# A change to a kernel

A Trainium2 kernel in Tile. Each change is traced through the code before it is run; then its result is given, and at the end why.

## The inputs

From the reference program:

~~~python
D_MODEL = 1024
BATCH = 1
SEQ = 1024
DEPTH = 1
N_META = 16
D_MIX = D_MODEL
EPS = 1e-6
DIFF_HEADS = 4
DIFF_QK_DIM = 64
DIFF_V_DIM = 2 * DIFF_QK_DIM
DIFF_WIDTH = DIFF_HEADS * DIFF_V_DIM
ATTN_BLOCK = 128
REL_BUCKETS = 32
REL_MAX_DIST = 128
HGRN_HEADS = 4
HGRN_EXPAND = 128
HGRN_WIDTH = D_MIX - DIFF_WIDTH
HGRN_HEAD_V = HGRN_WIDTH // HGRN_HEADS
HGRN_KDIM = HGRN_HEADS * HGRN_EXPAND
HGRN_CHUNK = 16
COL_SIZES = [DIFF_HEADS * 2 * DIFF_QK_DIM,
             DIFF_HEADS * 2 * DIFF_QK_DIM,
             DIFF_WIDTH,
             HGRN_KDIM,
             HGRN_KDIM,
             HGRN_WIDTH,
             HGRN_WIDTH]
IN_COLS = sum(COL_SIZES)
SPLITS = [int(s) for s in np.cumsum(COL_SIZES)[:-1]]
D_FF = 2816
CONV_WIDTH = 3
kernel_name = "hymba_diffattn_hgrn2_convffn_layer"
_drawn_inputs = setup_inputs
def setup_inputs(seed: int = 0) -> dict:
    key = jax.random.key(seed)
    ks = jax.random.split(key, 17)
    f32 = jnp.float32
    def nrm(k, shape, s):
        return jax.random.normal(k, shape, f32) * s
    def gain(k, shape):
        return 1.0 + 0.02 * jax.random.normal(k, shape, f32)
    return {
        "x": nrm(ks[0], (BATCH, SEQ, D_MODEL), 1.0),
        "meta_tokens": nrm(ks[1], (N_META, D_MODEL), 1.0),
        "rel_bias_table": nrm(ks[2], (REL_BUCKETS, DIFF_HEADS), 0.5),
        "hgrn_lb_logits": nrm(ks[3], (DEPTH + 1, HGRN_KDIM), 0.1),
        "ln_mix_pre": gain(ks[4], (DEPTH, D_MODEL)),
        "ln_mix_post": gain(ks[5], (DEPTH, D_MODEL)),
        "w_in": nrm(ks[6], (DEPTH, D_MODEL, IN_COLS), D_MODEL ** -0.5),
        "diff_lambda": nrm(ks[7], (DEPTH, 4, DIFF_QK_DIM), 0.1),
        "diff_subln": gain(ks[8], (DEPTH, DIFF_V_DIM)),
        "hgrn_gnorm": gain(ks[9], (DEPTH, HGRN_HEAD_V)),
        "w_out": nrm(ks[10], (DEPTH, D_MIX, D_MODEL), D_MIX ** -0.5),
        "ln_ffn_pre": gain(ks[11], (DEPTH, D_MODEL)),
        "ln_ffn_post": gain(ks[12], (DEPTH, D_MODEL)),
        "w_ffn_up": nrm(ks[13], (DEPTH, D_MODEL, 2 * D_FF), D_MODEL ** -0.5),
        "ffn_conv_w": nrm(ks[14], (DEPTH, CONV_WIDTH, 2 * D_FF), CONV_WIDTH ** -0.5),
        "ffn_conv_b": nrm(ks[15], (DEPTH, 2 * D_FF), 0.01),
        "w_ffn_down": nrm(ks[16], (DEPTH, D_FF, D_MODEL), D_FF ** -0.5),
    }
def setup_inputs(seed=0):
    import zlib
    import numpy as np
    out = dict(_drawn_inputs(seed))
    spreads = {}
    factors = {'ln_mix_post': 3.299,
     'diff_subln': 4.154,
     'hgrn_gnorm': 5.17,
     'ln_ffn_pre': 3.39,
     'ln_ffn_post': 4.999,
     'ffn_conv_b': 6.939}
    for name, (base, spread) in spreads.items():
        noise = np.random.default_rng([zlib.crc32(name.encode()), seed]).standard_normal(out[name].shape)
        drawn = base * np.exp(spread * noise) if base else spread * noise
        out[name] = __import__('jax').numpy.asarray(drawn.astype(out[name].dtype))
    for name, factor in factors.items():
        out[name] = (out[name] * factor).astype(out[name].dtype)
    return out
~~~

## The kernel

This version passes the check below. Parts that the changes do not touch are left out, as marked.

~~~python
import math
from contextlib import ExitStack, nullcontext
import concourse.bass as bass
import concourse.tile as tile
from concourse import mybir
from concourse._compat import with_exitstack
from concourse.masks import make_identity
F32 = mybir.dt.float32
F32R = mybir.dt.float32r
U8 = mybir.dt.uint8
AF = mybir.ActivationFunctionType
ALU = mybir.AluOpType
AX = mybir.AxisListType
PSUM = bass.MemoryType.PSUM
P = 128
META = 16
SEQ = 1024
L = META + SEQ
D = 1024
KD = D // P
DFF = 2816
NF = DFF // P
HEADS = 4
NBLK = 9
EPS = 1e-6
BIG = 9.0e18
NEG = -3.0e38
GROUPS = [(0, 3), (3, 6), (6, 9)]
WN = [258, 256]
C0 = [0, 514]
FA, FH, FO = 840, 800, 740
def start(i):
    return 0 if i == 0 else META + P * (i - 1)
def rows(i):
    return META if i == 0 else P
class Ordered:
    def __init__(self, tc, engine, state):
        self.tc, self.engine, self.state = tc, engine, state
    def __getattr__(self, name):
        call = getattr(self.engine, name)
        def issue(*args, **kw):
            ins = call(*args, **kw)
            return self.tc.keep_in_program_order(ins) if self.state["ordered"] else ins
        return issue
def interleave(dense, sides, fill, lead=0):
    sides = list(sides)
    live = True
    def feed(budget):
        nonlocal live
        while live and budget > 0:
            c = next(dense, False)
            if c is False:
                live = False
            elif c is None:
                return
            else:
                budget -= c
    feed(lead)
    while sides:
        for s in list(sides):
            c = next(s, False)
            if c is False:
                sides.remove(s)
                continue
            feed(fill * (c or 1))
    feed(1e12)
@with_exitstack
def layer_kernel(ctx: ExitStack, tc: tile.TileContext, x, meta, table, lbl, gpre, gpost, win,
                 lamv, subln, gnorm, wout, gfpre, gfpost, wup, cw, cb, wdown, onehot, masks, out):
    nc = tc.nc
    state = {"ordered": False}
    V, A = Ordered(tc, nc.vector, state), Ordered(tc, nc.scalar, state)
    G = Ordered(tc, nc.gpsimd, state)
    T, SY = nc.tensor, nc.sync
    def pool(name, bufs, side="left", space=None):
        kw = {"side": side} if space is None else {"space": space}
        cm = tc.tile_pool(name=name, bufs=bufs, reuse_waits="tile", **kw)
        return cm, cm.__enter__()
    def close(*cms):
        for cm in cms:
            cm.__exit__(None, None, None)
# ... lines 82 to 88 left out
    def const(shape, name, dt=F32):
        return cp.tile(shape, dt, tag=name, name=name)
# ... lines 91 to 101 left out
    nlam = const([P, 1], "nlam")
    cwt = const([P, 2 * NF, 3], "cwt")
    cbt = const([P, 2 * NF], "cbt")
    m0 = const([P, 2, KD, 2], "m0", F32R)
    hsc = dp.tile([SEQ, D], F32, tag="hsc", name="hsc")
    gsc = dp.tile([DFF, SEQ], F32, tag="gsc", name="gsc")
    tsc = dp.tile([4, DFF // 2, 512], F32, tag="tsc", name="tsc")
    msc = dp.tile([NBLK, P, 2, KD * P], F32, tag="msc", name="msc")
    rsc = dp.tile([HEADS, P * 384], F32, tag="rsc", name="rsc")
    def ps_in(name):
        return pp.tile([P, 512], F32, tag="ip", name=name, bufs=deep["ip"])
    def ps_m(name):
        return pp.tile([P, 512], F32, tag="m", name=name, bufs=deep["m"])
    def ps_s(name):
        return pp.tile([P, 2, 512], F32, tag="S", name=name)
    def split(hi, lo, raw, eng=None, after=None):
        A.copy(hi, raw)
        with nullcontext() if after is None else tc.issue_after(after.ins):
            (eng or G).tensor_tensor(lo, raw, hi.bitcast(F32), op=ALU.subtract)
    def load_split(src, name, where=None, bufs=4):
        raw = wp.tile([P, 512], F32, tag="wr", name=f"wr_{name}", bufs=3)
        hi = (where or wp).tile([P, 512], F32R, tag="wh", name=f"wh_{name}", bufs=bufs)
        lo = (where or wp).tile([P, 512], F32R, tag="wl", name=f"wl_{name}", bufs=bufs)
        last_load.append(SY.dma_start(raw, src))
        split(hi, lo, raw)
        return hi, lo
    def rstd_of(dst, ss, n):
        A.activation(dst, ss, AF.Ln, bias=eps[: dst.shape[0]], scale=1.0 / n)
        A.activation(dst, dst, AF.Exp, scale=-0.5)
    mx_cm, mxp = pool("mix", 1)
    def long_tile(name):
        return mxp.tile([P, 8, WN[0]], F32, tag="X0", name=name).rearrange("p a c -> p (a c)")
    def parts_tile(name):
        return mxp.tile([P, 2, 384], F32R, tag="ms", name=f"ms{name}", bufs=2)
    def parts_store(k, b0, b1, m, off):
        n = b1 - b0
        for l in range(2):
            SY.dma_start(msc[b0:b1, :, l, P * k:P * k + P].rearrange("b p c -> p b c"),
                         m[:, l, off:off + P * n].bitcast(F32).rearrange("p (b c) -> p b c", c=P))
    ws_cm, wsp = pool("wdsums", 6)
    at_cm, atp = pool("at", 1)
    ahi = atp.tile([P, KD, L], F32R, tag="ahi", name="ahi")
    alo = atp.tile([P, KD, L], F32R, tag="alo", name="alo")
    last_load = []
    def down_sums():
        def load(k):
            with tc.issue_after(last_load[-1].ins):
                for nm, kk, half in (("11", k, 0), ("12", k, 1), ("22", k + NF // 2, 1), ("21", k + NF // 2, 0)):
                    b[nm] = wsp.tile([P, 512], F32, tag="wd", name=f"wd{nm}_{k}")
                    SY.dma_start(b[nm], wdown[P * kk: P * (kk + 1), 512 * half: 512 * (half + 1)])
        b = {}
        load(0)
        yield
        yield
        for k in range(NF // 2):
            for j, d, p_, q_ in ((0, "11", "12", "11"), (2, "12", "22", "12"), (1, "22", "22", "11"), (3, "21", "21", "22")):
                V.tensor_tensor(b[d], b[p_], b[q_], op=ALU.subtract)
                with tc.issue_after(last_load[-1].ins):
                    SY.dma_start(tsc[j][P * k: P * (k + 1)], b[d])
                yield
            if k + 1 < NF // 2:
                load(k + 1)
                yield
    wd_sums = down_sums()
    at_p_cm, ap_ = pool("attn", 1, "right")
    z_cm, zp = pool("pre", 2, "right")
    def load_m(m, name, where=None, bufs=4):
        return [load_split(win[m][:, 512 * c: 512 * (c + 1)], f"{name}_{c}", where, bufs) for c in range(2)]
    def proj_group(g, parts, name, evac):
        b0, b1 = GROUPS[g]
        t0, t1 = start(b0), start(b1 - 1) + P
        n = t1 - t0
        pt = ps_in(f"pi_{name}_{g}")
        for k in range(KD):
            yield from proj_step(pt[:, :n], parts, k, t0, t1, lambda: evac(g, b0, b1, t0, t1, pt[:, :n]))
    def proj_step(pt, parts, k, t0, t1, evac):
        cost = max(115.0, 0.42 * (t1 - t0))
        hi, lo = parts[k // 4]
        s = slice(P * (k % 4), P * (k % 4 + 1))
        T.matmul(pt, hi[:, s], ahi[:, k, t0:t1], start=(k == 0), stop=False)
        yield cost
        T.matmul(pt, hi[:, s], alo[:, k, t0:t1], start=False, stop=False)
        yield cost
        T.matmul(pt, lo[:, s], ahi[:, k, t0:t1], start=False, stop=(k == KD - 1))
        if k == KD - 1:
            evac()
        yield cost
    gb = zp.tile([P, D], F32, tag="gb", name="gb", bufs=1)
    ones = zp.tile([P, 384], F32, tag="rb", name="ones", bufs=1)[:1, :P]
    G.memset(ones, 1.0)
    xts, xss = {}, {}
    def spare_tile(tag):
        return mxp.tile([P, 8, WN[0]], F32, tag=tag, name=f"{tag}_in").rearrange("p a c -> p (a c)")
    def load_x(i, where=None):
        xts[i] = zp.tile([P, D], F32, tag="xt", name=f"xt{i}", bufs=3) if where is None else where
        SY.dma_start(xts[i][: rows(i)], meta if i == 0 else x[P * (i - 1): P * i, :])
    def pre_stat(i):
        r = rows(i)
        xss[i] = zp.tile([P, D], F32, tag="xs", name=f"xs{i}", bufs=3)
        ss = zp.tile([P, 1], F32, tag="ss", name=f"ss{i}", bufs=3)
        A.activation(xss[i][:r], xts[i][:r], AF.Square, accum_out=ss[:r])
        rstd_of(ss[:r], ss[:r], D)
        return ss
    def pre_scale(i, half, ss):
        r = rows(i)
        cs = slice(512 * half, 512 * half + 512)
        V.scalar_tensor_tensor(xss[i][:r, cs], xts[i][:r, cs], ss[:r], gb[:r, cs], ALU.mult, ALU.mult)
    def pre_turn(i, half, pt):
        r = rows(i)
        for j in range(4):
            k = 4 * half + j
            T.transpose(pt[:, j * r:(j + 1) * r], xss[i][:r, P * k: P * (k + 1)], ident[:r, :r])
        pv = pt[:, : 4 * r].rearrange("p (k t) -> p k t", k=4)
        return pv, slice(4 * half, 4 * half + 4), slice(start(i), start(i) + r)
    def pre_hi(pv, ks, s):
        return A.copy(ahi[:, ks, s], pv)
    def pre_lo(pv, ks, s):
        return V.tensor_tensor(alo[:, ks, s], pv, ahi[:, ks, s].bitcast(F32), op=ALU.subtract)
    def pre_block(i):
        with tc.issue_after(last_hi.ins):
            ss = pre_stat(i)
        for half in range(2):
            pre_scale(i, half, ss)
        outs = [pre_turn(i, half, ps_m(f"px{i}_{half}")) for half in range(2)]
        for out_ in outs:
            pre_hi(*out_)
        for out_ in outs:
            pre_lo(*out_)
        yield
    def smalls():
        lg = zp.tile([P, 2, HEADS], F32, tag="lg", name="lg", bufs=1)
# ... lines 233 to 238 left out
        lmx = zp.tile([P, HEADS], F32, tag="lmx", name="lmx", bufs=1)
        V.tensor_tensor(lmx, lg[:, 0], lg[:, 1], op=ALU.max)
        for l in range(2):
            V.tensor_tensor(lg[:, l], lg[:, l], lmx, op=ALU.subtract)
        A.activation(lg, lg, AF.Exp)
        V.tensor_tensor(lmx, lg[:, 0], lg[:, 1], op=ALU.add)
# ... lines 245 to 248 left out
    def bias_tables():
        lv = zp.tile([P, 4, 64], F32, tag="lv", name="lv", bufs=1)
        SY.dma_start(lv, lamv.to_broadcast([P, 256]))
        le = zp.tile([P, 2], F32, tag="le", name="le", bufs=1)
# ... lines 253 to 255 left out
        A.activation(le, le, AF.Exp)
        V.tensor_tensor(nlam, le[:, 1:2], le[:, 0:1], op=ALU.subtract)
        V.tensor_scalar(nlam, nlam, -(0.8 - 0.6 * math.exp(0.0)), None, ALU.add)
        oh = zp.tile([32, 384], F32, tag="oh", name="oh", bufs=1)
        SY.dma_start(oh, onehot)
        tb = zp.tile([32, HEADS], F32, tag="tb", name="tb", bufs=1)
        SY.dma_start(tb, table)
        tbb = zp.tile([32, HEADS, P], F32, tag="tbb", name="tbb", bufs=1)
        V.tensor_copy(tbb, tb.rearrange("b (h o) -> b h o", o=1).to_broadcast([32, HEADS, P]))
        for h in range(HEADS):
            pt = ps_m(f"pb{h}")
            T.matmul(pt[:, :384], tbb[:, h], oh, start=True, stop=True)
            rb = zp.tile([P, 384], F32, tag="rb", name=f"rb{h}", bufs=1)
            V.tensor_copy(rb, pt[:, :384])
            V.tensor_scalar(rb[:, :256], rb[:, :256], rb[:, 0:1], None, ALU.subtract)
            G.memset(rb[:, 256:], NEG)
            SY.dma_start(rsc[h].rearrange("(p c) -> p c", p=P), rb)
            yield
    def to_nat(dst, srcT, b0, b1, name):
        pt = ps_m(f"pn_{name}")
        j0 = max(b0, 1)
        off = start(j0) - start(b0)
        n = b1 - j0
        if b0 == 0:
            T.transpose(pt[:, 256:384], srcT[:, :P], ident)
        for j in range(n):
            T.transpose(pt[:, P * j: P * (j + 1)], srcT[:, off + P * j: off + P * (j + 1)], ident)
        if b0 == 0:
            A.copy(dst[:META, 0], pt[:META, 256:384])
        A.copy(dst[:, j0:b1], pt[:, : P * n].rearrange("p (j c) -> p j c", c=P))
    def sigmoid(dst, e, src):
        A.activation(e, src, AF.Exp, scale=-1.0)
        V.tensor_scalar(e, e, BIG, None, ALU.min)
        A.activation(e, e, AF.Ln, bias=one)
        A.activation(dst, e, AF.Exp, scale=-1.0)
    late = []
    carry = []
    halved = [None]
    def carried():
        tails = list(carry)
        carry.clear()
        return tails
    def hgrn_in(h):
        t = {
            "f": hp.tile([P, L], F32, tag="f", name=f"f{h}"),
            "kr": hp.tile([P, L], F32, tag="kr", name=f"kr{h}"),
            "vn": hp.tile([P, NBLK, P], F32, tag="vn", name=f"vn{h}"),
            "q": long_tile(f"hq{h}")[:, :L],
            "h": h,
        }
        G.memset(t["vn"][:, 0], 0.0)
        def ev_f(g, b0, b1, t0, t1, pt):
            fs = t["f"][:, t0:t1]
            sigmoid(fs, t["kr"][:, t0:t1], pt)
            A.activation(t["kr"][:, t0:t1], fs, AF.Identity, bias=omlb[:, h:h + 1], scale=nomlb[:, h:h + 1])
            A.activation(fs, fs, AF.Identity, bias=lb[:, h:h + 1], scale=omlb[:, h:h + 1])
        def ev_q(g, b0, b1, t0, t1, pt):
            A.mul(t["q"][:, t0:t1], pt, 128 ** -0.5)
        def ev_i(g, b0, b1, t0, t1, pt):
            ht = hp.tile([P, 384], F32, tag="ht", name=f"ht{h}_{g}", bufs=3)
            A.copy(ht[:, : t1 - t0], pt)
            late.append((t["vn"], ht, b0, b1, f"vh{h}_{g}"))
        def ev_g(g, b0, b1, t0, t1, pt):
            if g == 0:
                t["gate"] = hp.tile([P, L], F32, tag="gate", name=f"gate{h}")
            s = hp.tile([P, 384], F32, tag="sg", name=f"sg{h}_{g}")[:, : t1 - t0]
            sigmoid(s, s, pt)
            V.tensor_tensor(t["gate"][:, t0:t1], pt, s, op=ALU.mult)
        return t, [(16 + h, f"hf{h}", ev_f), (12 + h, f"hq{h}", ev_q), (20 + h, f"hi{h}", ev_i), (24 + h, f"hg{h}", ev_g)]
    def flush():
        while late:
            to_nat(*late.pop(0))
    def hgrn_head(t, done=None):
        h, f, kr, vn = t["h"], t["f"], t["kr"], t["vn"]
        big = range(1, NBLK)
        t1 = hp.tile([P, L // 2], F32, tag="tt", name=f"tt{h}")
        t2 = hp.tile([P, 384], F32, tag="ht", name=f"t2{h}", bufs=3)[:, : L // 4]
        tree = [f, t1, t2]
        a32 = hp.tile([P, 384], F32, tag="sg", name=f"a32{h}")[:, :256].rearrange("p (n c) -> p n c", n=8)
        def q(t0, t1_):
            return t["q"][:, t0:t1_]
        def halve(src, dst):
            pr = src.rearrange("p (b two) -> p b two", two=2)
            halved[0] = G.tensor_tensor(dst, pr[:, :, 0], pr[:, :, 1], op=ALU.mult)
        halve(f, t1)
        halve(t1, t2)
        def diag():
            pt = ps_m(f"pd{h}")
            for b in big:
                for g in range(4):
                    r0 = start(b) + 32 * g
                    T.matmul(pt[32 * g:32 * g + 32, 32 * (b - 1):32 * b], kr[:, r0:r0 + 32], q(r0, r0 + 32), start=True, stop=True)
            T.matmul(pt[:META, 256:272], kr[:, :META], q(0, META), start=True, stop=True)
            V.tensor_tensor(q(0, L), q(0, L), f, op=ALU.mult)
            V.tensor_tensor(a32, pt[:, :256].rearrange("p (n c) -> p n c", n=8),
                            ident32.rearrange("p (o c) -> p o c", o=1).to_broadcast([P, 8, 32]), op=ALU.mult)
            V.tensor_tensor(am[:META, 8, :META], pt[:META, 256:272], ident32[:META, :META], op=ALU.mult)
# ... lines 353 to 410 left out
        def chain(g):
# ... lines 412 to 414 left out
            kn = hp.tile([P, 3, P], F32, tag="ht", name=f"kn{nm}", bufs=3)
# ... lines 416 to 424 left out
            for c in range(nn):
                b = b0 + c
                ns = hp.tile([P, P], F32, tag="st", name=f"st{nm}_{c}", bufs=5)
# ... lines 428 to 461 left out
    def norm_tiles(nm):
        return (hp.tile([P, 3, P], F32, tag="on", name=f"on{nm}", bufs=2),
                hp.tile([P, 8], F32, tag="nss", name=f"nss{nm}", bufs=2))
    def normed(k, b0, src, on, ss, C, n, gain, nm, raw=None, gate=None):
# ... lines 466 to 474 left out
        W = start(b0 + n - 1) + rows(b0 + n - 1) - start(b0)
# ... lines 476 to 483 left out
        def halves(hi, lo, cols):
            A.copy(hi, raw[:, cols])
            V.tensor_tensor(lo, raw[:, cols], hi.bitcast(F32), op=ALU.subtract)
# ... lines 487 to 495 left out
    kl = [ap_.tile([P, L], F32R, tag=f"kl{m}", name=f"kl{m}") for m in range(2)]
    for m in range(2):
        G.memset(kl[m][64 * (1 - m): 64 * (2 - m)].bitcast(F32), 0.0)
    az = [ap_.tile([P, P], F32, tag=f"az{m}", name=f"az{m}") for m in range(2)]
    for m in range(2):
        G.memset(az[m], 0.0)
    def attn_in(h):
        qs = [ap_.tile([P, L], F32R, tag=f"q{m}", name=f"q{m}_{h}") for m in range(2)]
        ks = [ap_.tile([P, L], F32R, tag=f"k{m}", name=f"k{m}_{h}") for m in range(2)]
        vn = ap_.tile([P, NBLK, P], F32, tag="avn", name=f"avn{h}")
        G.memset(vn[:, 0], 0.0)
        rr = ap_.tile([P, 256], F32, tag="rr", name=f"rr{h}")
        own = [slice(0, 64), slice(64, 128)]
        oth = [slice(64, 128), slice(0, 64)]
        def ev_q(g, b0, b1, t0, t1, pt):
            for m in range(2):
                A.mul(qs[m][own[m], t0:t1], pt[own[m]], 0.125)
                V.scalar_tensor_tensor(qs[m][oth[m], t0:t1], pt[own[m]], 0.125, qs[m][own[m], t0:t1].bitcast(F32), ALU.mult, ALU.subtract)
        def ev_k(g, b0, b1, t0, t1, pt):
            for m in range(2):
                A.copy(ks[m][own[m], t0:t1], pt[own[m]])
                V.tensor_tensor(kl[m][own[m], t0:t1], pt[own[m]], ks[m][own[m], t0:t1].bitcast(F32), op=ALU.subtract)
                A.copy(ks[m][oth[m], t0:t1], pt[own[m]])
        def ev_v(g, b0, b1, t0, t1, pt):
            vt = ap_.tile([P, 384], F32, tag="vt", name=f"vt{h}_{g}", bufs=1)
            A.copy(vt[:, : t1 - t0], pt)
            late.append((vn, vt, b0, b1, f"va{h}_{g}"))
        return (qs, ks, vn, rr), [(h, f"dq{h}", ev_q), (4 + h, f"dk{h}", ev_k), (8 + h, f"dv{h}", ev_v)]
    def attn(h, tens):
# ... lines 525 to 527 left out
        def scores(i):
            r = rows(i)
            q0 = start(i)
            W = q0 + r
            nm = f"{h}_{i}"
            pb = ap_.tile([P, 2, L], F32, tag="pb", name=f"pb{nm}", bufs=2)
            st = ap_.tile([P, 12], F32, tag="st", name=f"ast{nm}", bufs=3)
# ... lines 535 to 537 left out
            def qk_mm(dst, m, c0, n):
                T.matmul(dst, qs[m][:, q0:q0 + P], ks[m][:, c0:c0 + n], start=True, stop=False)
                T.matmul(dst, qs[m][:, q0:q0 + P], kl[m][:, c0:c0 + n], start=False, stop=True)
            nmx, sm, rc = st[:r, 0:2], st[:r, 2:4], st[:r, 4:5]
            if W <= 512:
                S = ps_s(f"S{nm}")
# ... lines 544 to 550 left out
            else:
                for m in range(2):
                    S = ps_s(f"S{nm}_{m}")
                    hw = (W if W <= 912 else 528) // 2
                    for p_ in range(2):
                        qk_mm(S[:, p_, :hw], m, p_ * hw, hw)
                    mx = nmx[:, m:m + 1]
                    if W <= 912:
# ... lines 559 to 562 left out
                    else:
                        E = ps_m(f"E{nm}_{m}")
# ... lines 565 to 580 left out
        def values(i):
            r = rows(i)
            q0 = start(i)
            W = q0 + r
            nm = f"{h}_{i}"
            pb = pend.pop(i)
            pieces = [list(range(j, min(j + 4, i + 1))) for j in range(0, i + 1, 4)]
            ats = []
            for pi, blks in enumerate(pieces):
                pt = ps_m(f"pt{nm}_{pi}")
                at = ap_.tile([P, len(blks) if pi == 2 else 4, P], F32, tag=f"at{pi // 2}", name=f"at{nm}_{pi}", bufs=2 - pi // 2)
                for jj, j in enumerate(blks):
                    b = rows(j) if i == 0 else P
                    T.transpose(pt[:b, jj * r:(jj + 1) * r], pb[:r, 0, start(j):start(j) + b], ident[:r, :r])
                pv = pt.rearrange("p (j q) -> p j q", j=4)[:, :, :r] if r == P else None
                n0 = len(blks)
                if pi == 0:
                    A.copy(az[i % 2][:META, :r], pt[:META, :r])
                lo = 1 if pi == 0 else 0
                if n0 > lo:
                    (A.copy if pi % 2 else V.tensor_copy)(at[:, lo:n0], pv[:, lo:n0])
                ats.append(at)
                yield 0.8 if i < 4 else 0.6
            pend["ats"] = ats, pieces
        def apply(i):
            r = rows(i)
            q0 = start(i)
            W = q0 + r
            nm = f"{h}_{i}"
            ats, pieces = pend.pop("ats")
            if "tail" in pend and i != 1:
                yield from pend.pop("tail")
            po = ps_m(f"pa{nm}")
# ... lines 614 to 625 left out
            if i == 0 or i % 3 == 2:
                n = i - i0 + 1
                tail = normed(h, i0, on[:r, :n], on, ss, r, n, sub8, f"a{nm}")
                next(tail)
                pend["tail"] = tail
        yield from scores(0)
# ... lines 632 to 634 left out
        for i in range(NBLK):
            if i + 2 < NBLK:
                ahead = scores(i + 2)
                yield next(ahead)
            yield from apply(i)
            if i + 2 < NBLK:
# ... lines 641 to 643 left out
            if i + 1 < NBLK:
                yield from values(i + 1)
        carry.append(pend.pop("tail"))
    def dense(tiles, preload=None, side=iter(())):
        parts = preload
        for idx, (m, name, evac) in enumerate(tiles):
            if parts is None:
                parts = load_m(m, name)
            nxt = load_m(tiles[idx + 1][0], tiles[idx + 1][1]) if idx + 1 < len(tiles) else None
            for g in range(3):
                next(side, None)
                for step, c in enumerate(proj_group(g, parts, name, evac)):
                    if step == 8:
                        flush()
                    yield c
            parts = nxt
    t_a, tiles = attn_in(0)
    grow = zp.tile([P, D], F32, tag="xt", name="grow", bufs=3)[:1]
    SY.dma_start(grow, gpre)
# ... lines 663 to 666 left out
    def raw_tile(j, c):
        if 2 * j + c < 3 or (j, c) == (1, 0):
            return wp.tile([P, 512], F32, tag="wr", name=f"wr_{tiles[j][1]}_{c}", bufs=3)
        n = 2 * j + c - 3
        return spare[0][:, 512 * n: 512 * (n + 1)]
    raws, parts = {}, [[None, None] for _ in range(3)]
    def load_raw(j, c):
        raws[j, c] = raw_tile(j, c)
        SY.dma_start(raws[j, c], win[tiles[j][0]][:, 512 * c: 512 * (c + 1)])
    for c in range(2):
        for j in range(2):
# ... lines 678 to 683 left out
    def weights(j, c):
        hi = wp.tile([P, 512], F32R, tag="wh", name=f"wh_{tiles[j][1]}_{c}", bufs=4)
        lo = wp.tile([P, 512], F32R, tag="wl", name=f"wl_{tiles[j][1]}_{c}", bufs=4)
        (G.tensor_copy if j else A.copy)(hi, raws[j, c])
        G.tensor_tensor(lo, raws[j, c], hi.bitcast(F32), op=ALU.subtract)
        parts[j][c] = hi, lo
    state["ordered"] = True
# ... lines 691 to 693 left out
    for half in range(2):
# ... lines 695 to 705 left out
    def turn(i, half):
        turned[i, half] = pre_turn(i, half, banks0[i][half])
    for i in (1, 2):
        for half in range(2):
            pre_scale(i, half, stat[i])
    pre_scale(0, 1, stat[0])
    for i, half in ((0, 0), (1, 0), (1, 1), (2, 0), (2, 1), (0, 1)):
# ... lines 713 to 729 left out
    for half in range(2):
        pre_scale(3, half, stat[3])
    third = [ap_.tile([P, 4, 512], F32R, tag="pb", name=f"w3{c}", bufs=2) for c in range(2)]
    def far_block(i):
        ss = pre_stat(i)
        A.mul(xss[i], xts[i], ss)
        for half in range(2):
            cs = slice(512 * half, 512 * half + 512)
            G.tensor_tensor(xss[i][:, cs], xss[i][:, cs], gb[:, cs], op=ALU.mult)
# ... lines 739 to 741 left out
    def head0_first():
        g0 = GROUPS[0]
        t0, t1 = start(g0[0]), start(g0[1] - 1) + P
        n = t1 - t0
        pts = [ps_in(f"pi_{tiles[j][1]}_0")[:, :n] for j in range(2)]
        def part(j, half, w, a, first=False, last=False):
            for k in range(4 * half, 4 * half + 4):
                T.matmul(pts[j], parts[j][half][w][:, P * (k % 4): P * (k % 4 + 1)], a[:, k, t0:t1],
                         start=(first and k == 0), stop=(last and k == KD - 1))
                if last and k == KD - 1:
                    tiles[j][2](0, *g0, t0, t1, pts[j])
                yield 115
        yield from part(0, 0, 0, ahi, True)
# ... lines 755 to 773 left out
    def ahead_of(n):
        for _ in range(n):
            next(first_group)
    def block(i):
        outs = [pre_turn(i, half, ps_m(f"px{i}_{half}")) for half in range(2)]
        his = [pre_hi(*out_) for out_ in outs]
        los = [pre_lo(*out_) for out_ in outs]
        return his[-1], los[-1]
# ... lines 782 to 785 left out
    for c in range(2):
        G.tensor_tensor(third[c][:, 1], raws[2, c], third[c][:, 0].bitcast(F32), op=ALU.subtract)
        parts[2][c] = third[c][:, 0], third[c][:, 1]
    ahead_of(16)
# ... lines 790 to 794 left out
    def head0(g):
        for j, (m, name, evac) in enumerate(tiles):
            for step, c in enumerate(proj_group(g, parts[j], name, evac)):
                if step == 8:
                    flush()
                yield c
    def pre_blocks(bs):
        for i in bs:
            yield from pre_block(i)
    interleave(head0(1), [pre_blocks([6, 7, 8])], 3600, 1800)
    with tc.issue_after(last_lo.ins):
        smalls()
    interleave(head0(2), [bias_tables()], 2600)
    close(z_cm, p_cm)
    p_cm, pp = pool("ps", 2, space=PSUM)
    deep.update(ip=2, m=2)
    h_cm, hp = pool("hgrn", 1, "right")
    mask = hp.tile([P, 5, 16], U8, tag="mask", name="mask")
    SY.dma_start(mask, masks)
    ident32 = hp.tile([P, 32], F32, tag="ident32", name="ident32")
    V.tensor_reduce(ident32, ident.rearrange("p (g j) -> p j g", g=4), axis=AX.X, op=ALU.add)
    am = hp.tile([P, NBLK, P], F32, tag="am", name="am")
    G.memset(am, 0.0)
    for h in range(HEADS):
        t_h, tiles_h = hgrn_in(h)
        interleave(dense(tiles_h, None, wd_sums), [attn(h, t_a)] + carried(), FA, 1500)
        if h < HEADS - 1:
            t_a, tiles_a = attn_in(h + 1)
            interleave(dense(tiles_a, None, wd_sums), [hgrn_head(t_h)] + carried(), FH, 1500)
    close(at_cm)
    wo_cm, wop = pool("wo", 7)
    y_cm, yp = pool("y0", 1)
    ml_cm, mlp = pool("mixload", 1)
    y0 = yp.tile([P, NBLK, 512], F32, tag="y0", name="y0")
    ssy = yp.tile([P, NBLK, 4], F32, tag="ssy", name="ssy")
    gpo0 = yp.tile([P, 512], F32, tag="gpo0", name="gpo0")
    def load_wo(n):
        res = []
        for k in range(KD):
            raw = wp.tile([P, 512], F32, tag="wr", name=f"wor{n}_{k}", bufs=3)
            last_load.append(SY.dma_start(raw, wout[P * k: P * (k + 1), 512 * n: 512 * (n + 1)]))
            if n == 0 and k < 2:
                hi = wp.tile([P, 512], F32R, tag="wh", name=f"woh{n}_{k}", bufs=4)
                lo = wp.tile([P, 512], F32R, tag="wl", name=f"wol{n}_{k}", bufs=4)
            elif k < 5 if n == 0 else k > 5:
                hi, lo = (wsp.tile([P, 512], F32R, tag="wd", name=f"wo{x}{n}_{k}") for x in "hl")
            else:
                hi = wop.tile([P, 512], F32R, tag="woh", name=f"woh{n}_{k}")
                lo = wop.tile([P, 512], F32R, tag="wol", name=f"wol{n}_{k}")
            if k % 2 or (n == 0 and k):
                split(hi, lo, raw, V)
            else:
# ... lines 847 to 849 left out
    def tok(i):
        return (2, 14) if i == 0 else (P, start(i))
    def out_part(m, py, wo, ks, first, last):
        r = m.shape[-1]
        for k in ks:
            hi, lo = wo[k]
            mh, ml = m[:, 0, k], m[:, 1, k]
            T.matmul(py[:r], mh, hi, start=(first and k == ks[0]), stop=False)
            yield 216
            T.matmul(py[:r], mh, lo, start=False, stop=False)
            yield 216
            T.matmul(py[:r], ml, hi, start=False, stop=(last and k == ks[-1]))
            yield 216
    SLOTS = (("X1", "X2", "mp", "X1", "X2", "mp", "X1", "X2"), ("mp", "X1", "X2", "mp", "X1", "X2", "X1", "mp"))
    def block_tile(n, i):
        tag = SLOTS[n][i - 1]
        if tag == "mp":
            return mlp.tile([P, 2, KD, P], F32R, tag="mp", name=f"mp{n}_{i}")
        t = mxp.tile([P, 8, WN[0]], F32R, tag=tag, name=f"mp{n}_{i}")
        return t.rearrange("p a c -> p (a c)")[:, : 2 * KD * P].rearrange("p (l k t) -> p l k t", l=2, k=KD)
    def block_load(m, i, k0, k1):
        SY.dma_start(m[:, :, k0:k1].bitcast(F32).rearrange("p l k t -> p l (k t)"), msc[i][:, :, P * k0:P * k1])
    def first_load(i):
        blocks[i] = block_tile(0, i)
        block_load(blocks[i], i, 0, 4)
        block_load(blocks[i], i, 4, 7)
    def second_load(i):
        blocks[i] = block_tile(1, i)
        block_load(blocks[i], i, 0, 4)
        block_load(blocks[i], i, 4, 7 if i == 1 else 8)
# ... lines 880 to 882 left out
    wo0 = load_wo(0)
    wo0_loaded = last_load[-1]
    SY.dma_start(gpo0, gpost[:, :512].to_broadcast([P, 512]))
    def y0_gain(p):
        r = tok(p)[0]
        return G.tensor_tensor(y0[:r, p], y0[:r, p], gpo0[:r], op=ALU.mult)
    def out_last(p):
        r = tok(p)[0]
        py = ps_in(f"pz{p}")
        m = m0[:, :, KD - 1:] if p == 0 else k7(p)
        for _ in out_part(m, py, wo0[KD - 1:], range(1), True, True):
            pass
        V.tensor_tensor(y0[:r, p], y0[:r, p], py[:r], op=ALU.add)
        junk = qp.tile([P, 512], F32, tag="junk", name=f"jz{p}", bufs=1)
        A.activation(junk[:r], y0[:r, p], AF.Square, accum_out=ssy[:r, p, 0:1])
        A.activation(ssy[:r, p, 0:1], ssy[:r, p, 0:1], AF.Identity, bias=eps[:r], scale=1.0 / D)
        if p < 3:
            y0_gain(p)
    def out_first():
        pys = {}
        steps = [(1, 0), (2, 0), (1, 1), (2, 1), (1, 2), (2, 2)] + [(i, c) for i in range(3, NBLK) for c in range(3)]
        KS = (range(0, 2), range(2, 4), range(4, 7))
        for i, c in steps:
# ... lines 906 to 912 left out
            if c == 2:
                A.copy(y0[:, i], pys.pop(i))
            if i == 4 and c == 2:
                py = ps_in("py0_0")
                yield from out_part(m0, py, wo0, range(7), True, True)
                A.copy(y0[:2, 0], py[:2])
    interleave(out_first(), [hgrn_head(t_h, set())] + carried(), FO, 4200)
    close(h_cm, at_p_cm)
    sw_cm, swp = pool("sums", 1, "right")
# ... lines 922 to 924 left out
    for p in (1, 0):
        a_cm, a2p = pool(f"a2_{p}", 1, "right")
        a_cms.append(a_cm)
        at2.append(a2p.tile([P, KD, 2 * WN[p]], F32, tag=f"at2_{p}", name=f"at2_{p}"))
# ... lines 929 to 931 left out
    def load_raw4(ft):
        raws.clear()
        for nm, m, c in (("11", ft, 0), ("22", ft + NF, 1), ("21", ft + NF, 0), ("12", ft, 1)):
            raws[nm] = swp.tile([P, 512], F32, tag="ra", name=f"ra{ft}_{nm}", bufs=5)
            with tc.issue_after(wo0_loaded.ins):
                SY.dma_start(raws[nm], wup[m][:, 512 * c: 512 * (c + 1)])
    def w_sum(nm, a, b, op):
        sums[nm] = wp.tile([P, 512], F32, tag="wr", name=f"ws{nm}", bufs=3)
        G.tensor_tensor(sums[nm], a, b, op=op)
        return sums[nm]
    def prep(q):
        ft, j = divmod(q, 7)
        if ft >= NF or q in made:
            return
        if j == 0:
            load_raw4(ft)
            src = raws["11"]
            w_sum("1", raws["21"], raws["22"], ALU.add)
        elif j == 1:
            src = w_sum("2", sums["1"], raws["11"], ALU.subtract)
        elif j == 2:
            src = sums["1"]
        elif j == 3:
            src = w_sum("3", raws["11"], raws["21"], ALU.subtract)
        elif j == 4:
            src = raws["12"]
        elif j == 5:
            src = raws["22"]
        else:
            src = w_sum("4", raws["12"], sums["2"], ALU.subtract)
        where = swp if q % 2 else wp
        hi = where.tile([P, 512], F32R, tag="wh", name=f"uh{q}", bufs=4)
        lo = where.tile([P, 512], F32R, tag="wl", name=f"ul{q}", bufs=4)
        split(hi, lo, src, G if j % 2 == 0 and j else V)
        made[q] = (hi, lo)
    plain = {}
    def prep_plain():
        load_raw4(0)
        for j, nm in enumerate(("11", "12", "21", "22")):
            where = swp if j % 2 else wp
            hi = where.tile([P, 512], F32R, tag="wh", name=f"uh{nm}", bufs=4)
            lo = where.tile([P, 512], F32R, tag="wl", name=f"ul{nm}", bufs=4)
            split(hi, lo, raws[nm], G, halved[0])
            plain[nm] = (hi, lo)
    prep_plain()
    wo = load_wo(1)
    m7 = ep.tile([P, 8, 2, P], F32R, tag="e1", name="m7")
    for i in range(1, NBLK):
        SY.dma_start(m7[:, i - 1].bitcast(F32), msc[i][:, :, P * (KD - 1):])
    gpo = qp.tile([P, 512], F32, tag="gpo", name="gpo", bufs=1)
    SY.dma_start(gpo, gpost[:, 512:].to_broadcast([P, 512]))
    gfb = qp.tile([P, D], F32, tag="gfb", name="gfb", bufs=1)
    SY.dma_start(gfb, gfpre.to_broadcast([P, D]))
    a2t = {}
    def post(i, py):
        r, t0 = tok(i)
        xh = qp.tile([P, D], F32, tag="xh", name=f"xh{i}")
# ... lines 989 to 993 left out
        else:
            a2 = bp.tile([P, D], F32, tag="a2", name=f"a2_{i}", bufs=1)
        tmp = qp.tile([P, 512], F32, tag="tmp", name=f"tmp{i}", bufs=1)
        junk = qp.tile([P, 512], F32, tag="junk", name=f"junk{i}", bufs=1)
# ... lines 998 to 1018 left out
        for half in range(2):
# ... lines 1020 to 1031 left out
    def t_tiles(p, j, where, tag):
        if len(tag) == 1:
            both = where.tile([P, 8, WN[p]], F32R, tag=tag[0], name=f"t{p}_{j}")
            return both[:, 0:4], both[:, 4:8]
        both = where.tile([P, 8, int(tag[1])], F32R, tag=tag[0], name=f"t{p}_{j}")
        return both[:, 0:4, : WN[p]], both[:, 4:8, : WN[p]]
    def t_split(p, j, src, where, *tag):
        hi, lo = t_tiles(p, j, where, tag)
        A.copy(hi, src)
        V.tensor_tensor(lo, src, hi.bitcast(F32), op=ALU.subtract)
        tt[p][j] = (hi, lo)
    def quarter(p, j):
        n = WN[p]
        a, c = {0: (0, 0), 7: (0, n), 4: (4, 0), 6: (4, n)}[j]
        return at2[p][:, a:a + 4, c:c + n]
    def t_sums(p, where, last):
        b11, b12, b21, b22 = (quarter(p, j) for j in (0, 7, 4, 6))
        V.tensor_tensor(b11, b12, b11, op=ALU.subtract)
        V.tensor_tensor(b12, b22, b12, op=ALU.subtract)
        V.tensor_tensor(b22, b22, b11, op=ALU.subtract)
        t_split(p, 1, b22, where, f"t{p}_1")
        t_split(p, 2, b11, where, f"t{p}_2")
        t_split(p, 3, b12, where, f"t{p}_3")
        V.tensor_tensor(b21, b21, b22, op=ALU.subtract)
        t_split(p, 5, b21, *last)
    def run(*args):
        for _ in out_part(*args):
            pass
    def k7(i):
        return m7[:, i - 1:i].rearrange("p b l t -> p l b t")
    for i in range(1, NBLK):
        py = ps_s(f"py1_{i}")[:, 0]
# ... lines 1064 to 1100 left out
    def outputs(ft, p):
        return [xup.tile([P, 2 * WN[0]], F32, tag=t, name=f"{t}{ft}_{p}") for t in ("ug", "uu")]
    def conv(ft, p, side, u):
        m = ft + NF * side
        w = 2 * WN[p] - 2
        c = cv.tile([P, 514], F32, tag=f"c{side}", name=f"c{side}_{ft}_{p}", bufs=2 if side else 3)[:, :w]
        A.activation(c, u[:, 2:2 + w], AF.Identity, bias=cbt[:, m:m + 1], scale=cwt[:, m, 2:3])
        V.scalar_tensor_tensor(c, u[:, 1:1 + w], cwt[:, m, 1:2], c, ALU.mult, ALU.add)
        V.scalar_tensor_tensor(c, u[:, 0:w], cwt[:, m, 0:1], c, ALU.mult, ALU.add)
        return c
    def gated(ft, p, ug, uu):
        cg = conv(ft, p, 0, ug)
        A.activation(cg, cg, AF.Gelu_apprx_tanh)
        cu = conv(ft, p, 1, uu)
        G.tensor_tensor(cg, cg, cu, op=ALU.mult)
        SY.dma_start(gsc[P * ft: P * (ft + 1), C0[p]:C0[p] + 2 * WN[p] - 2], cg)
    def plain_unit(p, bank):
        n = WN[p]
        us = outputs(0, p)
        for col in range(2):
            for side in range(2):
                pt = bank(f"pq{p}_{col}{side}")[:, :n]
                for kh in range(2):
                    hi, lo = plain[f"{side + 1}{kh + 1}"]
                    th, tl = tt[p][(0, 4, 7, 6)[2 * col + kh]]
                    for k in range(4):
                        s = slice(P * k, P * (k + 1))
                        T.matmul(pt, hi[:, s], th[:, k], start=(kh + k == 0), stop=False)
                        T.matmul(pt, hi[:, s], tl[:, k], start=False, stop=False)
                        T.matmul(pt, lo[:, s], th[:, k], start=False, stop=(kh == 1 and k == 3))
                A.copy(us[side][:, col * n:(col + 1) * n], pt)
                yield
        gated(0, p, *us)
        yield
    def unit(ft, p, bank):
        n = WN[p]
        nm = f"{ft}_{p}"
        ug, uu = outputs(ft, p)
        x1, u2, u3 = (xup.tile([P, WN[0]], F32, tag=t, name=f"{t}_{nm}")[:, :n] for t in ("x1", "u2", "u3"))
        def mm(j, pt, first):
            hi, lo = made[7 * ft + j]
            th, tl = tt[p][j]
            for k in range(4):
                s = slice(P * k, P * (k + 1))
                T.matmul(pt, hi[:, s], th[:, k], start=(first and k == 0), stop=False, skip_group_check=True)
                T.matmul(pt, hi[:, s], tl[:, k], start=False, stop=False, skip_group_check=True)
                T.matmul(pt, lo[:, s], th[:, k], start=False, stop=(k == 3), skip_group_check=True)
        pa = bank(f"pa{nm}")[:, :n]
        mm(0, pa, True)
        A.copy(x1, pa)
        yield
        pb = bank(f"pb{nm}")[:, :n]
        mm(1, pb, True)
        marks[ft, p] = V.tensor_tensor(u2, pb, x1, op=ALU.add)
        yield
        pc = bank(f"pc{nm}")[:, :n]
        mm(2, pc, True)
        yield
        mm(3, pb, False)
        V.tensor_tensor(u3, pb, x1, op=ALU.add)
        V.tensor_tensor(uu[:, n:2 * n], pc, u3, op=ALU.add)
        yield
        mm(4, pa, False)
        A.copy(ug[:, :n], pa)
        yield
        mm(5, pb, False)
        V.tensor_tensor(uu[:, :n], pb, x1, op=ALU.add)
        yield
        mm(6, pc, False)
        V.tensor_tensor(ug[:, n:2 * n], pc, u2, op=ALU.add)
        gated(ft, p, ug, uu)
        yield
    free = [ps_in("pq0"), ps_in("pq1")]
    both = ps_s("pq2")
    free += [both[:, 0], both[:, 1]]
    p0 = plain_unit(0, lambda nm: free.pop(0))
    next(p0)
    trans(7)
    t_split(1, 0, quarter(1, 0), tp, "t1_0")
    t_split(1, 4, quarter(1, 4), tp, "t1_4")
    for _ in range(3):
        next(p0)
    trans(8)
    t_split(1, 7, quarter(1, 7), tp, "t1_5")
# ... lines 1185 to 1188 left out
    def ps_b(name):
        return p3.tile([P, 512], F32, tag="b", name=name)
    t2_cm, t2p = pool("tsplit2", 1)
    p1 = plain_unit(1, ps_b)
    for j in range(4):
        prep(7 + j)
        next(p1)
    t_sums(1, t2p, (tp, "t1_5"))
    close(a_cms.pop(), b_cm)
    v_cm, cv = pool("conv", 2, "right")
    dn_cm, dn = pool("down", 4, "right")
    next(p0)
    for j in range(4, 7):
        prep(7 + j)
    for ft in range(1, NF):
        units = [unit(ft, p, ps_b) for p in range(2)]
        for j in range(7):
            prep(7 * (ft + 1) + j)
            for u in units:
                next(u)
            if (ft, j) == (1, 1):
                with tc.issue_after(marks[1, 1].ins):
                    next(p1)
    close(t2_cm, t_cm, xu_cm, mx_cm)
    f_cm, fp = pool("fin", 1)
    NH, TAIL = NF // 2, 3
    ORDER = (1, 2, 5, 6, 3, 7, 4)
    keep = {nm: fp.tile([P, NH, 512], F32, tag=nm, name=nm) for nm in ("ga", "gb", "gc", "gs")}
    c11 = fp.tile([P, 4, 512], F32, tag="c11", name="c11")
    x5 = fp.tile([P, 4, 512], F32, tag="x5", name="x5")
    gfo = fp.tile([P, D], F32, tag="gfo", name="gfo")
    ssd = fp.tile([P, 8, 2], F32, tag="ssd", name="ssd")
    x1 = ep.tile([P, 4, 512], F32, tag="e0", name="x1")
    u2 = ep.tile([P, 4, 512], F32, tag="e1", name="u2")
    SY.dma_start(gfo, gfpost.to_broadcast([P, D]))
    def g_src(k, half):
        return gsc[P * k: P * (k + 1), 512 * half: 512 * (half + 1)]
    def g_in(k, half, nm):
        t = dn.tile([P, 512], F32, tag="gk", name=f"gi{nm}_{k}")
        SY.dma_start(t, g_src(k, half))
        return t
    def w_in(pr, k):
        t = swp.tile([P, 512], F32, tag="ra", name=f"wi{pr}_{k}", bufs=5)
        if pr in (5, 6, 7, 4):
            SY.dma_start(t, tsc[(5, 6, 7, 4).index(pr)][P * k: P * (k + 1)])
        else:
            kk, half = {1: (k, 0), 2: (k + NH, 0), 3: (k + NH, 1)}[pr]
            SY.dma_start(t, wdown[P * kk: P * (kk + 1), 512 * half: 512 * (half + 1)])
        return t
    def sums5(k):
        SY.dma_start(keep["gc"][:, k], g_src(k, 1))
        b = g_in(k + NH, 1, "5")
        V.tensor_tensor(keep["gs"][:, k], keep["gc"][:, k], b, op=ALU.add)
        SY.dma_start(keep["ga"][:, k], g_src(k, 0))
    def operands(pr, k):
# ... lines 1244 to 1251 left out
        elif pr == 6:
            V.tensor_tensor(gs, gs, ga, op=ALU.subtract)
            a = gs
        elif pr == 3:
            V.tensor_tensor(gb, gb, gs, op=ALU.subtract)
            a = gb
        elif pr == 7:
            V.tensor_tensor(ga, ga, gc, op=ALU.subtract)
            a = ga
        else:
            a = g_in(k + NH, 1, "4")
        b = w_in(pr, k)
        nm = f"{pr}_{k}"
        gh = dn.tile([P, 512], F32R, tag="gh", name=f"gh{nm}")
        gl = dn.tile([P, 512], F32R, tag="gl", name=f"gl{nm}")
        split(gh, gl, a, V)
        wh = wp.tile([P, 512], F32R, tag="wh", name=f"wh{nm}", bufs=4)
        wl = wp.tile([P, 512], F32R, tag="wl", name=f"wl{nm}", bufs=4)
# ... lines 1270 to 1276 left out
    def ahead(i):
        if i < len(steps):
            with tc.high_priority() if i == 0 else nullcontext():
                ready[i] = operands(*steps[i])
        for k in early.get(i, []):
            sums5(k)
    banks = {}
    def mms(i, m):
        pr, k = steps[i]
        gh, gl, wh, wl = ready[i]
        s = slice(P * m, P * (m + 1))
        py = banks[pr][m]
        T.matmul(py, gh[:, s], wh, start=(k == 0 and pr not in (3, 7)), stop=False, skip_group_check=True)
        T.matmul(py, gh[:, s], wl, start=False, stop=False, skip_group_check=True)
        T.matmul(py, gl[:, s], wh, start=False, stop=(k == NH - 1), skip_group_check=True)
    hhs = {}
    def squares(src, m, c):
        sq = fp.tile([P, 512], F32, tag="sq", name=f"sq{m}_{c}")
        A.activation(sq, src, AF.Square, accum_out=ssd[:, m, c:c + 1])
    def rstd(m, c):
        s_ = ssd[:, m, c:c + 1]
        A.activation(s_, s_, AF.Ln, bias=ssd[:, m, 1 - c:2 - c], scale=1.0 / D)
        A.activation(s_, s_, AF.Exp, scale=-0.5)
        return s_
    def as_bias(m, c):
        s_ = ssd[:, m, c:c + 1]
        A.activation(s_, s_, AF.Identity, bias=eps, scale=1.0 / D)
    def evac(pr, m, py):
# ... lines 1305 to 1315 left out
        elif pr == 3:
# ... lines 1317 to 1320 left out
            hh = fp.tile([P, D], F32, tag="hh", name=f"hh{m}", bufs=2)
# ... lines 1322 to 1347 left out
    LOOK = 3
    for i in range(LOOK):
        ahead(i)
    for i, (pr, k) in enumerate(steps):
        ahead(i + LOOK)
        if k == 0:
# ... lines 1354 to 1356 left out
            if pr == 4:
                hh4 = fp.tile([P, 4, D], F32, tag="gs", name="hh4")
# ... lines 1359 to 1372 left out
_NAMES = ["x", "meta", "table", "lbl", "gpre", "gpost", "win", "lamv", "subln", "gnorm", "wout",
# ... lines 1374 to 1376 left out
    def c(a):
        return np.ascontiguousarray(a)
# ... lines 1379 to 1412 left out
def kernel(**inputs):
# ... lines 1414 to 1419 left out
    for name in _NAMES:
        a = arrays[name]
        feed[f"in_{name}_dram"] = a
        args.append(nc.dram_tensor(f"in_{name}_dram", a.shape, mybir.dt.from_np(a.dtype), kind="ExternalInput").ap())
    args.append(nc.dram_tensor("out_0_dram", (SEQ, D), F32, kind="ExternalOutput").ap())
# ... lines 1425 to 1429 left out
~~~

## The check

Each version is built for the chip and then run in the instruction-level simulator with its race detector on. The run must end, and the outputs must be finite and agree with the reference within bounds. A version can fail by a data race, a semaphore race, a deadlock, NaN or inf, wrong values, a read of memory that it has not written, or a refusal by the build. The simulator fills memory that was never written with NaN and refuses most reads of bytes that still belong to an earlier tile. Tile gives a tile its slot at its first write; tiles of one tag take their slots in the order in which the code first writes them, while other ready work may be reordered; a deadlock over slots is found when the kernel is built. The race detector takes semaphore waits and drains, with what follows from them, as order. Queue order serves between TensorE's matmuls and transposes, except in the row-tile case below; on another engine it does not order a compute instruction's write after an earlier compute instruction's read, whatever the distance. It also counts as data races, when nothing orders them, two engines on one PSUM bank and 32-partition quadrant, reads included; two matmuls from different row tiles of one tiling mode into one bank and quadrant; and two Pool instructions in which different Q7 cores both read or both write the same 16 partitions, the cores being counted from each operand's start partition. A wait on an engine's compute instruction covers its earlier compute instructions. Most reads of SBUF or PSUM bytes last written under another tensor's name are refused, padding included.

## Change 1, to the kernel above

~~~diff
--- before.py
+++ after.py
@@ -143,26 +143,6 @@
     ahi = atp.tile([P, KD, L], F32R, tag="ahi", name="ahi")
     alo = atp.tile([P, KD, L], F32R, tag="alo", name="alo")
     last_load = []
-    def down_sums():
-        def load(k):
-            with tc.issue_after(last_load[-1].ins):
-                for nm, kk, half in (("11", k, 0), ("12", k, 1), ("22", k + NF // 2, 1), ("21", k + NF // 2, 0)):
-                    b[nm] = wsp.tile([P, 512], F32, tag="wd", name=f"wd{nm}_{k}")
-                    SY.dma_start(b[nm], wdown[P * kk: P * (kk + 1), 512 * half: 512 * (half + 1)])
-        b = {}
-        load(0)
-        yield
-        yield
-        for k in range(NF // 2):
-            for j, d, p_, q_ in ((0, "11", "12", "11"), (2, "12", "22", "12"), (1, "22", "22", "11"), (3, "21", "21", "22")):
-                V.tensor_tensor(b[d], b[p_], b[q_], op=ALU.subtract)
-                with tc.issue_after(last_load[-1].ins):
-                    SY.dma_start(tsc[j][P * k: P * (k + 1)], b[d])
-                yield
-            if k + 1 < NF // 2:
-                load(k + 1)
-                yield
-    wd_sums = down_sums()
     at_p_cm, ap_ = pool("attn", 1, "right")
     z_cm, zp = pool("pre", 2, "right")
     def load_m(m, name, where=None, bufs=4):
@@ -644,14 +624,13 @@
             if i + 1 < NBLK:
                 yield from values(i + 1)
         carry.append(pend.pop("tail"))
-    def dense(tiles, preload=None, side=iter(())):
+    def dense(tiles, preload=None):
         parts = preload
         for idx, (m, name, evac) in enumerate(tiles):
             if parts is None:
                 parts = load_m(m, name)
             nxt = load_m(tiles[idx + 1][0], tiles[idx + 1][1]) if idx + 1 < len(tiles) else None
             for g in range(3):
-                next(side, None)
                 for step, c in enumerate(proj_group(g, parts, name, evac)):
                     if step == 8:
                         flush()
@@ -817,10 +796,10 @@
     G.memset(am, 0.0)
     for h in range(HEADS):
         t_h, tiles_h = hgrn_in(h)
-        interleave(dense(tiles_h, None, wd_sums), [attn(h, t_a)] + carried(), FA, 1500)
+        interleave(dense(tiles_h), [attn(h, t_a)] + carried(), FA, 1500)
         if h < HEADS - 1:
             t_a, tiles_a = attn_in(h + 1)
-            interleave(dense(tiles_a, None, wd_sums), [hgrn_head(t_h)] + carried(), FH, 1500)
+            interleave(dense(tiles_a), [hgrn_head(t_h)] + carried(), FH, 1500)
     close(at_cm)
     wo_cm, wop = pool("wo", 7)
     y_cm, yp = pool("y0", 1)
@@ -1200,12 +1179,28 @@
     next(p0)
     for j in range(4, 7):
         prep(7 + j)
+    def down_sums(k):
+        b = {}
+        for nm, kk, half in (("11", k, 0), ("12", k, 1), ("22", k + NF // 2, 1), ("21", k + NF // 2, 0)):
+            b[nm] = dn.tile([P, 512], F32, tag="gk", name=f"wd{nm}_{k}")
+            SY.dma_start(b[nm], wdown[P * kk: P * (kk + 1), 512 * half: 512 * (half + 1)])
+        yield
+        for j, d, p_, q_ in ((0, "11", "12", "11"), (2, "12", "22", "12"), (1, "22", "22", "11"), (3, "21", "21", "22")):
+            V.tensor_tensor(b[d], b[p_], b[q_], op=ALU.subtract)
+            SY.dma_start(tsc[j][P * k: P * (k + 1)], b[d])
+            yield
+    def all_sums():
+        for k in range(NF // 2):
+            yield from down_sums(k)
+    wd_sums = all_sums()
     for ft in range(1, NF):
         units = [unit(ft, p, ps_b) for p in range(2)]
         for j in range(7):
             prep(7 * (ft + 1) + j)
             for u in units:
                 next(u)
+            if ft > 1 and j in (1, 3, 5):
+                next(wd_sums, None)
             if (ft, j) == (1, 1):
                 with tc.issue_after(marks[1, 1].ins):
                     next(p1)
~~~

### Trace

1. The diff, hunk by hunk.
 - Hunk 1 removes the generator `down_sums`. It filled `wsp` tag "wd" (6 slots) from `wdown`, combined the tiles on VectorE, and stored to `tsc[0..3]`.
 - Hunk 2 removes the `side` parameter of `dense` and its `next(side, None)`.
 - Hunk 3 changes the two `dense` calls in the head loop to match.
 - Hunk 4 adds `down_sums(k)`, `all_sums` and `wd_sums` before the `ft` loop. Its tiles are `dn` tag "gk" (4 slots of `[P, 512]` F32, 2048 bytes a partition). It is stepped at `ft > 1 and j in (1, 3, 5)`.

2. Does any printed line still need the removed names? `wd_sums` was used only in the two `dense` calls, and both are edited. `dense` now takes `(tiles, preload=None)` and is called with one argument. `last_load` stays, since `load_split` and `load_wo` append to it and `wo0_loaded = last_load[-1]` follows `load_wo(0)`. `NF`, `tsc`, `dn` and `wdown` all exist at the new place, `dn` being opened a few lines above.

3. Does the new schedule finish all eleven k? One `down_sums(k)` has one yield after the loads and four after the stores, so 5. Eleven make 55. The loop runs ft = 2..21, 20 values with 3 calls each, which is 60.
 - Call 1 (ft=2, j=1) loads k=0. Calls 2 to 5 do its four sums and stores. Call 6 (ft=3, j=5) loads k=1.
 - Call 55 has index 54, 54 // 3 = 18, so ft = 20, j = 1. It resumes before the last subtraction of k=10, issues that and the store to `tsc[3][1280:1408]`, then yields.
 - Call 56 exhausts the generator, and 57 to 60 return None through the default. All 44 stores are traced before the loop ends.

4. Are the values the same? The first sum is 11 := 12 - 11. Then 12 := 22 - 12 reads the raw 22. Then 22 := 22 - (12 - 11), and 21 := 21 - that. The tuple is identical to the removed one, and j indexes the same planes. For k=10, 22 comes from `wdown` block 10 + 11 = 21, rows 2688..2815, the last block. The rows of `tsc` end at 1408 = DFF // 2. `w_in` reads the planes through `(5, 6, 7, 4).index(pr)`, unchanged.

5. Who writes `tsc` before it is read? The first printed read is `SY.dma_start(t, tsc[...])` inside `w_in` for pr 5, in the steps after the loop. The gap between write and read has shrunk, and both are DMAs, so queue order would not serve: the Trainium skill's DMA page says that two DMAs through one engine are not ordered and that the dependent one must wait for the completion semaphore. `tsc` is a tile of the DRAM pool `dp`, as `gsc` is. Its accesses are recorded as dependencies and get that semaphore wait. `gsc` takes the same route with a shorter gap: stores from `gated` in ft=21, loads in `g_in` and `sums5`. The wait follows the access record and not the distance, so the new place is ordered too.

6. Slots of "gk". k=0 takes all four for 11, 12, 22, 21. k=1's first load, tile `wd11_1`, needs one of these four slots. The accessors of `wd11_0` are its load, the first subtraction, the store to `tsc[0]` and the third subtraction that reads it. All were traced in calls 1 to 4, before call 6. The same holds for 12 (last reader: its store in call 3), 22 (the fourth subtraction and store) and 21 (store in call 5). No accessor of an old tile is traced after the new tile's first write, so no cycle arises.

7. Could the in-place sums race with the stores? `V.tensor_tensor(b["11"], b["12"], b["11"])` writes b11, and the store reads it. Nothing writes b11 again until slot reuse, which waits for the release of the tile, the store's completion included. For b12, the write in the second sum follows the first sum's read of b12 on VectorE. Queue order alone does not cover a write after a read there, but this is a tracked dependency, so it gets a wait. b22 is read by the second sum and overwritten by the third, likewise tracked.

8. "gk" after the loop. `g_in` takes `gk` tiles of the same shape and dtype. The first may be in `operands(*steps[0])` under `tc.high_priority()`. Can the raised priority put it ahead of the wd tiles? Tiles of one tag are first written in code order, so it has to wait for the k=10 slots, whose releases depend on nothing in `operands`. Tag "ra" meets the same situation there, used by `load_raw4` in the loop and then `w_in`. No loop of waits appears. `operands` is partly left out.

9. Can the new SY DMAs block the SY queue in a cycle? A load for k+1 waits for the stores of k, earlier on the same queue. Those stores wait for VectorE sums, which wait for the loads of k, earlier still. The VectorE sums sit between unit evacuations that depend on matmuls of the same or earlier j, and on `prep` splits traced before. Every edge points backward in trace order.

10. Space. "gk" with 4 buffers of 2048 bytes already belonged to `dn`, which is opened before the loop and stays open over it; `g_in` has the same shape. The pool's size therefore does not change. `wsp` keeps tag "wd" with 6 buffers through `load_wo`: n=0 uses k = 2..4, 6 tiles; n=1 uses k = 6, 7, 4 tiles. The total cannot be formed from the printed lines, but there is no growth.

11. Where does the `dn` region lie? It is opened on the right after `close(a_cms.pop(), b_cm)`, so its bytes may have held the closed tiles `at2_*` or `a2`. The wd loads have no data inputs and may be hoisted, yet their first write must wait for those tiles' releases. The whole 2048 bytes of each tile are written by the load before VectorE reads `b[nm]`, under the same tile name, so neither stale nor unwritten bytes are read.

12. What goes with the removed block? Its VectorE ops and DMAs no longer sit between the head phases' instructions. Any wait emitted for them belonged to them; the waits of the remaining instructions are computed anew from their own accesses. `wsp`'s slots now see `load_wo` tiles as first tenants, and `split` writes hi and lo in full before the matmuls read them.

13. Operand legality: `tensor_tensor` subtract on F32 SBUF tiles, all at start partition 0, so no mixed quadrants; the DMAs cover 128 partitions, DRAM to SBUF and back. No PSUM bank is touched.

14. Weighing: no fault was found. The riskiest new access is the reload of "gk" slots right behind the stores to `tsc`, together with the later `w_in` read. It is closed by all accessors being traced before the next load and by the 55 steps fitting in 60 calls. What remains is the unseen part of `operands` and the space around the loop. The forecast is a pass.

Verdict before the run: it passes the check (chance of passing: 88 in 100).

### Result

The version passed the check. It also gave the right result on a Trainium2 chip.

## Why change 1 passed

A near version produced NaN or inf:

~~~text
NonfiniteError: tsc_89 has 65536 nan elements, 100%
~~~

From that version to this one:

~~~diff
--- before.py
+++ after.py
@@ -1193,5 +1193,4 @@
         for k in range(NF // 2):
             yield from down_sums(k)
-            yield
     wd_sums = all_sums()
     for ft in range(1, NF):
~~~

The risk is a count: the generator that fills `tsc` is advanced a fixed number of times, and nothing drains the rest. `if ft > 1 and j in (1, 3, 5): next(wd_sums, None)` runs 3 times for each ft from 2 to 21, 60 calls. One `down_sums(k)` yields once after its loads and four times after its stores. With a bare `yield from down_sums(k)`, eleven k need 55 calls, and the store to `tsc[3]` for k=10 is traced in call 55, at ft=20, j=1.

The near version had a further `yield` after each k, so 6 per k and 66 in all. Its call 60 stops at the extra yield of k=9, and k=10 is never loaded, subtracted or stored. Rows 1280 to 1407 of all four planes of `tsc` stay unwritten. The message's 65536 nan elements, 100%, equal 128 × 512, one block as `w_in` loads it; that the block is k=10 is the likely reading, since the message names no row. The rule comes from the code's counts and from the check's NaN fill of unwritten memory. Ordering of the traced stores and later loads comes from Tile's recorded dependencies, and the slots of "gk" are reused only after all accessors of the earlier tile were traced.

The trace in hindsight. The forecast was right. Step 3 decided it: "Eleven make 55" against "which is 60", with the last store in call 55; recounted, both hold, and call 55 does fall at ft=20, j=1. It is the same count that separates this version from the near one. Step 6's accessor lists, step 4's in-place values and rows 2688..2815, and step 10's 6 and 4 tiles also recount correctly. Step 8 rested partly on the left-out lines of `operands`, step 10 on a total that cannot be formed, and step 11 guessed at earlier tenants of the region. The pass settles these for the build and the simulator: space sufficed, no slot cycle was found, and no stale or unwritten bytes were read. The right result on the chip is reported separately.

To carry over. When stores are moved into a generator advanced by a fixed number of `next(..., None)` calls, count the calls and the yields up to the last store: nothing else drains a generator left unfinished.
